# A change to a kernel

A Trainium2 kernel in raw Bass. Each change is traced through the code before it is run; then its result is given, and at the end why.

## The inputs

From the reference program:

~~~python
D_MODEL = 1024
BATCH = 1
SEQ = 1024
DEPTH = 1
DEC_BATCH = 8
DEC_SEQ = 8
PAST_LEN = 1024
PAGE_SIZE = 128
SB_HEADS = 8
SB_HEAD_DIM = 64
SB_WIDTH = SB_HEADS * SB_HEAD_DIM
Q_BLOCK = 128
SB_BIAS_INIT = -6.0
SSM_INNER = D_MODEL
SSM_HEAD_DIM = 64
SSM_HEADS = SSM_INNER // SSM_HEAD_DIM
SSM_GROUPS = 2
SSM_STATE = 128
CONV_WIDTH = 4
SSM_CHUNK = 128
CONV_DIM = SSM_INNER + 2 * SSM_GROUPS * SSM_STATE
PEER_HEADS = 8
PEER_KEYS = 128
PEER_EXPERTS = PEER_KEYS * PEER_KEYS
PEER_KEY_DIM = 256
PEER_TOPK = 16
PEER_TOKEN_BLOCK = 128
EPS = 1e-6
IN_SPLIT_SIZES = (SB_WIDTH, SB_WIDTH, SB_WIDTH, SSM_INNER, CONV_DIM, SSM_HEADS, D_MODEL, D_MODEL)
IN_PROJ_COLS = 3 * SB_WIDTH + SSM_INNER + CONV_DIM + SSM_HEADS + 2 * D_MODEL
kernel_name = 'hybrid_stickbreak_ssd_peer_decode_step'
~~~

The reference program's inputs, by name, type and shape:

~~~text
x_prompt: float32 [1, 1024, 1024]
x_sample: float32 [8, 8, 1024]
cache_k: float32 [1, 80, 128, 8, 64]
cache_v: float32 [1, 80, 128, 8, 64]
state_conv: float32 [1, 8, 3, 1536]
state_ssm: float32 [1, 8, 16, 64, 128]
page_table: int32 [8, 8]
c_prompt: float32 [1, 1024]
c_sample: float32 [8, 1024]
norm1_w: float32 [1, 1024]
norm2_w: float32 [1, 1024]
w_ada: float32 [1, 1024, 6144]
b_ada: float32 [1, 6144]
w_in: float32 [1, 1024, 6160]
sb_bias: float32 [1, 8]
conv_w: float32 [1, 4, 1536]
conv_b: float32 [1, 1536]
dt_bias: float32 [1, 16]
a_log: float32 [1, 16]
d_skip: float32 [1, 16]
ssm_norm_w: float32 [1, 1024]
w_br_attn: float32 [1, 512, 1024]
w_br_ssm: float32 [1, 1024, 1024]
w_out: float32 [1, 1024, 1024]
peer_w_query: float32 [1, 1024, 2048]
peer_keys1: float32 [1, 128, 128]
peer_keys2: float32 [1, 128, 128]
peer_u: float32 [1, 16384, 1024]
peer_v: float32 [1, 16384, 1024]
norm_f_w: float32 [1024]
~~~

## The kernel

This version passes the check below. Parts that the changes do not touch are left out, as marked.

~~~python
from contextlib import ExitStack, contextmanager
import numpy as np
import concourse.bass as bass
from concourse import mybir
ALU = mybir.AluOpType
ACT = mybir.ActivationFunctionType
AX = mybir.AxisListType
F32 = mybir.dt.float32
F16 = mybir.dt.float16
I32 = mybir.dt.int32
U32 = mybir.dt.uint32
P = 128
D = 1024
KC = D // P
# ... lines 15 to 35 left out
GRP = 4
NGRP = NK // GRP
# ... lines 38 to 42 left out
FULL = EH * TOPK
BLOCKS = 2
NROWS = BLOCKS * FULL
# ... lines 46 to 70 left out
    def __init__(self, eng, sem, passed=None):
        self.eng, self.sem, self.passed, self.base, self.n = eng, sem, passed, 0, 0
# ... lines 73 to 102 left out
    same = r // LS == q // LS
# ... lines 104 to 111 left out
def build(nc, a):
    with ExitStack() as top:
        taken = []
        def sem(name):
            taken.append(nc.alloc_semaphore(name=name))
            return taken[-1]
# ... lines 118 to 153 left out
        s["row_v"], s["row_u"] = keep("row_v", [P, NROWS], U32), keep("row_u", [P, NROWS], U32)
        s["row_gate"], s["row_coef"] = keep("row_gate", [P, NROWS]), keep("row_coef", [P, NROWS])
# ... lines 156 to 158 left out
                nc.sbuf_tensor("onehot_space", [P, 7 * SUB * NK], F16) as s["onehots"], \
# ... lines 160 to 180 left out
class Norm:
    def __init__(self, nc, sem, name, src, squares, s, psum, chunks=KC, rstd=None, splits=SPLITS):
# ... lines 183 to 197 left out
    def roots(self, act):
        for i, (t0, n) in enumerate(self.splits):
# ... lines 200 to 219 left out
    def vector(self, dve):
        for i, (t0, n) in enumerate(self.splits):
# ... lines 222 to 252 left out
class Sweep:
    def __init__(self, nc, ctx, sem, name, tops, ring, spare=()):
        self.tops, self.ring = tops, ring
# ... lines 256 to 264 left out
    def load_turn(self, eng, turn, per, k, src):
        if not isinstance(turn, int) or turn * per + k >= self.ring:
# ... lines 267 to 270 left out
    def vector(self, dve, turn, per, k, first=0):
# ... lines 272 to 274 left out
        out = self.tops[:, n:n + 1] if isinstance(n, int) else self.tops[:, bass.ds(n, 1)]
        dve.tensor_reduce(out, self.buf[k % self.ring], AX.X, ALU.max, apply_absolute_value=True).then_inc(self.swept, 1)
class Turned:
# ... lines 278 to 280 left out
        self.rows = ctx.enter_context(nc.sbuf_tensor(name + "_rows", [P, 2, D], F32))
# ... lines 282 to 288 left out
        at = k * self.FILLS + fill
# ... lines 290 to 298 left out
    def scalar(self, act, turn, per, k, fill, first=0):
        at, slot = k * self.FILLS + fill, k % 2
# ... lines 301 to 305 left out
        if fill == self.FILLS - 1:
            act.wait_ge(self.taken, turn * (per * self.FILLS) + at + 1 + len(self.banks))
            n = turn * per + (first + k)
            to = self.a["u_rows"][n] if isinstance(n, int) else self.a["u_rows"][bass.ds(n, 1)].rearrange(
# ... lines 310 to 358 left out
def product(pe, bank, left, right, first, last):
    for x, parts in ((0, (0, 1)), (1, (0,))):
        for q, (t0, n) in enumerate(SPLITS):
# ... lines 362 to 369 left out
def ada_phase(nc, a, s, sem):
# ... lines 371 to 373 left out
    with ExitStack() as ctx:
        ring = ctx.enter_context(nc.sbuf_tensor("ada_ring", [P, MOD_FIRST, KC, P], F32))
        cond = ctx.enter_context(nc.sbuf_tensor("cond", [P, KC, N], F32))
        rows = ctx.enter_context(nc.sbuf_tensor("mod_rows", [N, MOD_FIRST, P], F32))
# ... lines 378 to 382 left out
        x_in = [sem(f"x_in{k}") for k in range(2)]
# ... lines 384 to 389 left out
        with nc.Block() as block:
            @block.sync
            def _(sp):
# ... lines 393 to 400 left out
                for k in range(KC):
                    sp.dma_start(s["x"][:, k, :], a["x"][:, k, :]).then_inc(x_in[k * 2 // KC], 16)
# ... lines 403 to 406 left out
            def _(act):
                act.wait_ge(small_in, 48)
                act.activation(cond_act[:, :, :], cond[:, :, :], ACT.Silu).then_inc(cond_ready, 1)
                norm.scalar(act, x_in)
# ... lines 411 to 446 left out
def project_phase(nc, a, s, sem):
    TURNS = NCH // RING
    with ExitStack() as ctx:
        def sb(name, shape):
            return ctx.enter_context(nc.sbuf_tensor(name, shape, F32))
        ring, w_in = s["w_in"], s["w_in_loaded"]
# ... lines 453 to 491 left out
        with nc.Block() as block:
# ... lines 493 to 529 left out
            def _(pe):
                def turn(i, last, swept=None):
                    for u in range(RING):
# ... lines 533 to 535 left out
                        for k in range(KC):
                            if isinstance(i, int) and u == 0:
# ... lines 538 to 572 left out
            def _(act):
# ... lines 574 to 589 left out
                def take(i, func, row0, dest, swept, last=False):
                    for u in range(RING):
# ... lines 592 to 601 left out
                        for j, (t0, n) in enumerate(SPLITS):
# ... lines 603 to 621 left out
                with act.Fori(CH_X // RING, CH_G // RING) as i:
                    act.wait_ge(unit_ready, i + 1)
                    for u in range(RING):
                        b = u % 2
                        for j, (t0, n) in enumerate(SPLITS):
# ... lines 627 to 652 left out
            def _(dve):
# ... lines 654 to 666 left out
                def take_scales(i):
                    scales.take(dve, link.link, i)
                    if isinstance(i, int) and i == 0:
# ... lines 670 to 729 left out
                def set_unit(i):
                    dve.wait_ge(banks_free, i * (RING * NS) + 2 * NS)
                    if isinstance(i, int) and i == 0:
# ... lines 733 to 771 left out
def attend_phase(nc, a, s, sem):
    with ExitStack() as ctx:
# ... lines 774 to 847 left out
        V_LOAD_AT = {step: k for k, step in enumerate((*range(1, 9), *range(13, 21)))}
        V_SWEEP_AT = {step: k for k, step in enumerate((*range(3, 11), *range(16, 24)))}
        assert len(V_LOAD_AT) == len(V_SWEEP_AT) == V_PASS and V_PASS % GRP == 0
        def rounds(eng, body):
            for u in range(2):
                body(0, u)
            with eng.Fori(1, HEADS // 2) as i:
                for u in range(2):
                    body(i, u)
        with nc.Block() as block:
            @block.sync
            def _(sp):
                def load_pages(c, part):
                    for q in range(part * NSEQ // 2, (part + 1) * NSEQ // 2):
                        for j in range(NPAGE):
                            at = q * NPAGE + j
                            page = sp.value_load(pages[0:1, at:at + 1], min_val=0, max_val=POOL - 1)
                            part_of = slice(c, c + 1) if isinstance(c, int) else bass.ds(c, 1)
                            src = a["cache_k"][bass.ds(page, 1), :, part_of, :].rearrange("o p c k -> (o p) (c k)")
                            sp.dma_start(kp[:, q, j, :], src).then_inc(k_in[part], 16)
                def load(h, u):
                    row = h * HD if isinstance(h, int) else bass.ds(h * HD, HD)
                    rows = slice(row, row + HD) if isinstance(h, int) else row
# ... lines 871 to 897 left out
            def _(pool):
                def fetch(h, u):
                    cols = bass.ds(h * HD, HD) if not isinstance(h, int) else slice(h * HD, h * HD + HD)
                    pool.tensor_copy(v[:, u, :, :], s["v_tok"][:, 0:TILES, cols]).then_inc(v_ready, 1)
                def fetch_pages(c, part):
                    cols = slice(c * P, (c + 1) * P) if isinstance(c, int) else bass.ds(c * P, P)
# ... lines 904 to 1065 left out
            def _(dve):
# ... lines 1067 to 1113 left out
                def sample(i, u, n):
                    if isinstance(i, int) and u == 0:
                        new_part(n)
                    z = zp[:, :].rearrange("p (j r) -> p j r", r=P)
                    at = SLOTS_OF_FIRST if isinstance(i, int) else SLOTS
# ... lines 1119 to 1122 left out
                    if step == at["soften"]:
                        dve.wait_ge(s_logged, i + 1)
                        if isinstance(i, int):
                            dve.wait_ge(new_ready, 2)
                        heads = slice(2 * i, 2 * i + 2) if isinstance(i, int) else bass.ds(i * 2, 2)
# ... lines 1128 to 1138 left out
                def head(i, u):
                    base = i * (2 * NSTEP) + u * NSTEP
                    bias = bias_v[:, u:u + 1]
                    dve.tensor_copy(bias, s["par"][:, bass.ds(i * 2 + (u + W_SB), 1)] if not isinstance(i, int) else
# ... lines 1143 to 1200 left out
            def _(act):
# ... lines 1202 to 1206 left out
                def keep_scores(i):
                    act.wait_ge(zp_done, i * 2 + 2)
                    at = slice(i, i + 1) if isinstance(i, int) else bass.ds(i, 1)
# ... lines 1210 to 1228 left out
                def take_past(i):
                    act.wait_ge(o_turned, i + 1)
                    at = slice(i, i + 1) if isinstance(i, int) else bass.ds(i, 1)
# ... lines 1232 to 1237 left out
                def sample(i, u, n):
                    first = isinstance(i, int) and u == 0
# ... lines 1240 to 1247 left out
                    at = SLOTS_OF_FIRST if isinstance(i, int) else SLOTS
# ... lines 1249 to 1257 left out
                def load_v(i, k):
                    g = i * (V_PASS // GRP) + k // GRP
                    src = a["v"][g, :, k % GRP, :] if isinstance(i, int) else a["v"][
                        bass.ds(g, 1), :, k % GRP, :].rearrange("o p d -> p (o d)")
                    v_sweep.load_turn(act, i, V_PASS, k, src)
                def head(i, u):
                    base = i * (2 * NSTEP) + u * NSTEP
                    bias = bias_a[:, u:u + 1]
                    act.copy(bias, s["par"][:, bass.ds(i * 2 + (u + W_SB), 1)] if not isinstance(i, int) else
# ... lines 1267 to 1300 left out
                    for half in range(2):
                        cols = slice(half * HALF, (half + 1) * HALF)
                        act.dma_start(a["o"][bass.ds(at, HD) if not isinstance(i, int) else slice(at, at + HD), cols],
# ... lines 1304 to 1306 left out
                rounds(act, head)
# ... lines 1308 to 1351 left out
        ring = sb("ada_rest", [P, RING, KC, P])
# ... lines 1353 to 1695 left out
def merge_phase(nc, a, s, sem):
    with ExitStack() as ctx:
# ... lines 1698 to 1727 left out
        with nc.Block() as block:
# ... lines 1729 to 1736 left out
            def _(sp):
# ... lines 1738 to 1758 left out
                sp.dma_start(a["x_mid"], x[:, :, :]).then_inc(x_out, 16)
                sp.wait_ge(x_out, 16)
            @block.tensor
            def _(pe):
# ... lines 1763 to 1767 left out
                with pe.Fori(0, KC // 2) as i:
                    for u in range(2):
                        pe.wait_ge(br_in[u], (i + 1) * 64)
                        for j, (t0, n) in enumerate(SPLITS):
# ... lines 1772 to 1778 left out
                        for j, (t0, n) in enumerate(SPLITS):
# ... lines 1780 to 1788 left out
                with pe.Fori(0, KC // 2) as i:
                    for u in range(2):
                        pe.wait_ge(out_in[u], (i + 1) * 16)
                        pe.wait_ge(mix_taken, i * 2 + u + 1)
                        for j, (t0, n) in enumerate(SPLITS):
# ... lines 1794 to 1815 left out
            def _(dve):
# ... lines 1817 to 1830 left out
                with dve.Fori(0, KC // 2) as i:
                    for u in range(2):
                        dve.wait_ge(br_in[u], (i + 1) * 64)
                        for j, (t0, n) in enumerate(SPLITS):
# ... lines 1835 to 1844 left out
                with dve.Fori(0, KC // 2) as i, link.turns(i, KC // 2, 2):
                    for u in range(2):
# ... lines 1847 to 1851 left out
                        src = [(t0, ps[:, u * NS + j, 0:min(n, SEQ - t0)]) for j, (t0, n) in enumerate(SPLITS)]
# ... lines 1853 to 1859 left out
def query_phase(nc, a, s, sem):
    with ExitStack() as ctx:
# ... lines 1862 to 1887 left out
        with nc.Block() as block:
# ... lines 1889 to 1913 left out
            def _(pe):
                def queries(c, beside=None):
# ... lines 1916 to 1920 left out
                    for q, (t0, n) in enumerate(SPLITS):
# ... lines 1922 to 1933 left out
                def scores(c):
                    pe.wait_ge(q_taken, 4 + (c + 1) * NS)
                    for b, (t0, t1) in enumerate(BANK):
# ... lines 1937 to 1951 left out
            def _(act):
                def take(c):
                    if c >= 2:
                        act.wait_ge(sc_done, (c - 1) * 3)
                    for q, (t0, n) in enumerate(SPLITS):
# ... lines 1957 to 1985 left out
            def _(dve):
                link = Chain(dve, chain)
                def take(c):
                    if c >= 2:
                        dve.wait_ge(sc_out[c % 2], 16 * (c // 2))
                    for b, (t0, t1) in enumerate(BANK):
# ... lines 1992 to 2072 left out
    def chunk(self, per=1, off=0, to=1):
        n = (self.n + off) // to * per
        return n if self.i is None else self.i * (TURN // to * per) + n
def dots_phase(nc, a, s, sem):
    with ExitStack() as ctx:
# ... lines 2078 to 2096 left out
        row_dot = sb("row_dot", [P, NROWS])
# ... lines 2098 to 2133 left out
        w_in, g_in = sem("first_w_in"), sem("first_g_in")
        v_hi, v_split, weighed, a_hi, a_split = (
# ... lines 2136 to 2165 left out
        assert sum(ROWS_FIRST) + (DENSE - 1) * sum(ROWS_TURN) + sum(ROWS_TAIL) == NROWS, (
            sum(ROWS_FIRST), sum(ROWS_TURN), sum(ROWS_TAIL))
        with nc.Block() as block:
# ... lines 2169 to 2209 left out
            def _(pool):
                for n in range(NROWS):
# ... lines 2212 to 2219 left out
            def _(pe):
# ... lines 2221 to 2247 left out
                def dots(at, beside=None):
                    pe.wait_ge(u_split, at.chunk(off=1))
                    for q, (t0, n) in enumerate(DSPLITS):
# ... lines 2251 to 2287 left out
            def _(act):
# ... lines 2289 to 2295 left out
                def gelu(at, beside=None):
# ... lines 2297 to 2299 left out
                    for q, (t0, n) in enumerate(DSPLITS):
# ... lines 2301 to 2335 left out
                def lead_a(j):
                    act.wait_ge(weighed, j + 1)
# ... lines 2338 to 2372 left out
                for x in range(TAIL):
# ... lines 2374 to 2389 left out
                    if x == TAIL - 2:
                        lead_v(1)
                        lead_v(GRP - 1)
                        act.wait_ge(row_dotted, NROWS)
                        act.activation(row_dot[:, :], row_dot[:, :], ACT.Gelu_apprx_tanh).then_inc(row_acted, 1)
            @block.vector
            def _(dve):
# ... lines 2397 to 2423 left out
                def select(t, piece):
# ... lines 2425 to 2461 left out
                    if piece == 10:
# ... lines 2463 to 2466 left out
                        for n, (by, op) in enumerate(((4, ALU.logical_shift_right), (15, ALU.bitwise_and),
# ... lines 2468 to 2552 left out
                rows = iter(range(NROWS))
# ... lines 2554 to 2584 left out
                    dot_rows(ROWS_FIRST[x])
                for t in range(DENSE - 1):
                    for x in range(HALF_TURN):
                        rest(body(None, t, x))
                        if x == 0:
                            gate_rest(t)
                        if x in ONEHOT_AT:
                            onehots(t, ONEHOT_AT[x])
                        if 0 < x < 14:
                            select(BLOCKS + t + 1, x - 1)
                        dot_rows(ROWS_TURN[x])
                for x in range(TAIL):
                    at = tail(x)
                    if at.n + 2 < NK:
                        rest(at)
                    if x == 0:
                        gate_rest(DENSE - 1)
                    if x in ONEHOT_LAST:
                        onehots(DENSE - 1, ONEHOT_LAST[x])
                    dot_rows(ROWS_TAIL[x])
                def rest_v(at, j):
                    dve.wait_ge(v_hi, at + 1)
                    dve.scalar_tensor_tensor(group["v_part"](1, j), group["v"][:, j, :],
                                             units[:, V_SCALE:V_SCALE + 1], group["v_part"](0, j), ALU.mult,
                                             ALU.subtract).then_inc(v_split, 1)
                def weigh(j):
                    if j == 0:
                        dve.wait_ge(g_in, 16)
                        dve.wait_ge(w_in, 32)
                    x = group["w"][:, :, j, :]
                    dve.tensor_tensor(x, x, by_block(group["g"][:, j, :]), ALU.mult).then_inc(weighed, 1)
                def rest_a(j):
                    dve.wait_ge(a_hi, j + 1)
                    dve.scalar_tensor_tensor(by_block(group["a"][:, 1, j, :]), group["w"][:, :, j, :],
                                             units[:, A_SCALE:A_SCALE + 1], by_block(group["a"][:, 0, j, :]), ALU.mult,
                                             ALU.subtract).then_inc(a_split, 1)
                rest_v(0, 0)
                for j in range(GRP):
                    weigh(j)
                rest_v(1, 1)
                rest_v(2, GRP - 1)
                rest_v(3, 2)
                for j in range(GRP):
                    rest_a(j)
                dve.wait_ge(row_acted, 1)
                dve.tensor_tensor(s["row_coef"][:, :], row_dot[:, :], s["row_gate"][:, :], ALU.mult)
def sums_phase(nc, a, s, sem):
    with ExitStack() as ctx:
        def sb(name, shape, dt=F32):
            return ctx.enter_context(nc.sbuf_tensor(name, shape, dt))
        group = s["first"]
        w = [group["w"], sb("w_groups", [P, NTB, GRP, TB])]
        gl = group["g"]
        v = [group["v"], sb("v_group", [P, GRP, D])]
        v16_odd = sb("v_parts", [P, 2, GRP, D], F16)
        a16 = [group["a"], sb("act_parts", [P, 2, GRP, TD], F16)]
        def v_part(r, x, j):
            return v16_odd[:, x, j, :] if r else group["v_part"](x, j)
        RR = 5
        spare = sb("rows_in", [P, RR - 1, D])
        row = [s["rstd"][:, 0:D]] + [spare[:, r, :] for r in range(RR - 1)]
        sum_unit = sb("sum_unit", [P, 1])
        BANKS, HELD = 4, 4
        ps = ctx.enter_context(nc.psum_tensor("totals_ps", [P, BANKS + HELD, 512], F32))
        back_ps = ps[:, BANKS, :]
        row_in = [sem(f"row_in{r}") for r in range(RR)]
        row_added = sem("row_added")
        back_done, back_taken, held_taken = sem("back_done"), sem("back_taken"), sem("held_taken")
        w_in = [sem(f"wt_in{r}") for r in range(2)]
        v_in = [sem(f"v_in{r}") for r in range(2)]
        g_in = sem("g_in")
        weighed, a_hi, a_split, v_hi, v_split = (
            sem("weighed"), sem("a_hi"), sem("a_split"), sem("v_hi"), sem("v_split"))
        sum_done, sum_taken, chain = sem("sum_done"), sem("sum_taken"), sem("sums_chain")
        acc, units = s["acc"], s["units"]
        PER = KC * ND
        EVERY = PER // HELD
        MOVED = PER - HELD
        WORKED = NGRP - 2
        big = [s["h"][:, :, TD + x * P:TD + (x + 1) * P] for x in range(BLOCKS)]
# ... lines 2665 to 2671 stand in the diff
            sem("y_final"), sem("y_out"), sem("dense_gated"), sem("rows_gated"))
        squares_added, rows_squared, rows_folded = sem("squares_added"), sem("rows_squared"), sem("rows_folded")
        squares = s["onehots"][:, 0:6 * TD].bitcast(F32).rearrange("p (r t) -> p r t", t=TD)
        row_squares = s["onehots"][:, 2 * GRP * TD:4 * GRP * TD].bitcast(F32)[:, 0:KC * (SEQ - TD + TS)]
        row_squares = row_squares.rearrange("p (k t) -> p k t", k=KC)
        norm = Norm(nc, sem, "norm_f", acc, squares, s, ps[:, BANKS:BANKS + NS, :],
                    splits=((TD, T - TD), *DSPLITS))
        def square_of(k):
            return squares[:, 1 + (k + 1) % 2 if k else 0, :]
        x_slots = [s["u"][:, :, :, :].rearrange("p j k e -> p (j k e)"), s["scores"],
                   spare[:, :, :].rearrange("p r d -> p (r d)")]
        def x_of(k):
            return x_slots[k // 3][:, k % 3 * T:(k % 3 + 1) * T]
        def flat(x):
            return x.rearrange("p (b t) -> p b t", t=TB)
        def held(at):
            return at % EVERY == EVERY - 1
        def bank(at):
            return BANKS + at // EVERY if held(at) else (at - at // EVERY) % BANKS
        def rounds(eng, turn, first=0):
            for r in range(2 * first):
                turn(r, r % 2, r // 2)
            with eng.Fori(first, LOOPS) as i:
                for r in range(2):
                    turn(i * 2 + r, r, i)
            turn(LAST - 1, 0, LOOPS)
            turn(LAST, 1, LOOPS)
        with nc.Block() as block:
            @block.sync
            def _(sp):
                def load_v(g, r):
                    sp.dma_start(v[r][:, :, :], a["v"][g]).then_inc(v_in[r], 16)
                def load_w(g, r):
                    cols = slice(g * GRP, (g + 1) * GRP) if isinstance(g, int) else bass.ds(g * GRP, GRP)
                    sp.dma_start(w[r].rearrange("p b e t -> p b (e t)"),
                                 a["w"][:, :, cols, :].rearrange("b p e t -> p b (e t)")).then_inc(w_in[r], 16)
                def load_g(g):
                    cols = slice(g * GRP, (g + 1) * GRP) if isinstance(g, int) else bass.ds(g * GRP, GRP)
                    sp.dma_start(gl[:, :, :], a["g"][cols, :, :].rearrange("e p t -> p e t")).then_inc(g_in, 16)
# ... lines 2711 to 2716 stand in the diff
                    for k in range(KC):
                        if k == 0:
# ... lines 2719 to 2732 stand in the diff
                        return
                    sp.wait_ge(v_split, g * GRP + GRP)
                    load_v(g + 2, r)
                    sp.wait_ge(a_split, g * GRP + GRP)
                    load_w(g + 2, r)
                rounds(sp, turn)
                for k in range(KC):
                    sp.wait_ge(y_ready, k + 1)
                    sp.dma_start(a["y_out"][:, k, :], acc[:, k, :]).then_inc(y_out, 16)
                sp.wait_ge(y_out, 16 * KC)
            @block.tensor
            def _(pe):
                def back(b):
                    pe.wait_ge(row_added, 1 + FULL * (b // 2 + 1))
                    if b > 0:
                        pe.wait_ge(back_taken, b)
                    else:
                        pe.wait_ge(held_taken, 1)
                    const = s["const"]
                    for n in range(4):
                        k = b % 2 * 4 + n
                        mm = pe.transpose(back_ps[:, n * P:(n + 1) * P], big[b // 2][:, k, :], const[:, C_ID:C_ID + P])
                    mm.then_inc(back_done, 1)
                def total(g, r, i):
                    pe.wait_ge(v_split, g * GRP + GRP)
                    pe.wait_ge(a_split, g * GRP + GRP)
                    for m in range(KC):
                        for q, (t0, n) in enumerate(DSPLITS):
                            at = m * ND + q
                            if not held(at):
                                pe.wait_ge(sum_taken, g * MOVED + at - at // EVERY + 1)
                            begins = not held(at) or isinstance(g, int) and g == 0
                            ends = not held(at) or isinstance(g, int) and g == LAST
                            for j in range(GRP):
                                mm = triple(pe, ps[:, bank(at), 0:n],
                                            lambda x: v_part(r, x, j)[:, m * P:(m + 1) * P],
                                            lambda y: a16[r][:, y, j, t0:t0 + n], begins and j == 0,
                                            ends and j == GRP - 1)
                            mm.then_inc(sum_done, 1)
                            if isinstance(g, int) and g == LAST and m in (2, 3):
                                back(m * ND - 4 + q)
                pe.sem_inc(sum_done, PER)
                rounds(pe, total, 1)
                pe.wait_ge(back_taken, BACKS)
                pe.wait_ge(held_taken, NS)
                ones = s["const"][:, C_ONE:C_ONE + P]
                pe.wait_ge(rows_folded, 2)
                for k in range(2):
                    mm = pe.matmul(norm.psum[:, 0, 0:T - TD], ones, row_squares[:, k, :], start=(k == 0),
                                   stop=(k == 1))
                mm.then_inc(norm.summed, 1)
                for k in (0, *range(DVE_ADDS + 1, KC)):
                    if k == 0:
                        pe.wait_ge(squares_added, DVE_ADDS)
                    else:
                        pe.wait_ge(norm.squared, k + 1)
                    for q, (t0, n) in enumerate(DSPLITS):
                        mm = pe.matmul(norm.psum[:, 1 + q, 0:n], ones, square_of(k)[:, t0:t0 + n], start=(k == 0),
                                       stop=(k == KC - 1))
                        if k == KC - 1:
                            mm.then_inc(norm.summed, 1)
            @block.scalar
            def _(act):
                def lead_v(r, j):
                    act.activation(v_part(r, 0, j), v[r][:, j, :], ACT.Copy,
                                   scale=units[:, V_SCALE:V_SCALE + 1]).then_inc(v_hi, 1)
                def lead_a(g, r, j):
                    act.wait_ge(weighed, g * GRP + j + 1)
                    act.activation(flat(a16[r][:, 0, j, :]), w[r][:, :, j, :], ACT.Copy,
                                   scale=units[:, A_SCALE:A_SCALE + 1]).then_inc(a_hi, 1)
                def parts(g, r, i):
                    act.wait_ge(sum_done, g * PER)
                    act.wait_ge(v_in[r], i * 16 + 16 * r)
                    for j in range(GRP):
                        lead_v(r, j)
                    for j in range(GRP):
                        lead_a(g, r, j)
                def turn(g, r, i):
                    if not isinstance(g, int) or g < LAST:
                        parts(g + 1, 1 - r, i + r)
                act.sem_inc(v_hi, GRP)
                act.sem_inc(a_hi, GRP)
                for r in range(2):
                    act.wait_ge(s["g_out"][r], 16 * NK // 2)
                rounds(act, turn)
                def take_back(b):
                    act.wait_ge(back_done, b + 1)
                    x = back_ps.rearrange("p (k t) -> p k t", t=P)
                    k = slice(b % 2 * 4, (b % 2 + 1) * 4)
                    act.copy(big[b // 2][:, k, :], x).then_inc(back_taken, 1)
                def square(k):
                    act.wait_ge(dense_gated, k + 1)
                    if k > 2:
                        act.wait_ge(squares_added, k - 2)
                    act.activation(square_of(k), acc[:, k, 0:TD], ACT.Square).then_inc(norm.squared, 1)
                act.wait_ge(weighed, NGRP * GRP)
                square(0)
                square(1)
                take_back(0)
                take_back(1)
                square(2)
                take_back(2)
                take_back(3)
                square(3)
                act.wait_ge(rows_gated, 1)
                act.wait_ge(sum_done, NGRP * PER)
                act.activation(row_squares, acc[:, :, TD:T], ACT.Square).then_inc(rows_squared, 1)
                for k in range(4, KC):
                    square(k)
                norm.roots(act)
            @block.vector
            def _(dve):
                link = Chain(dve, chain)
                def weigh(g, r, i, js):
                    for j in js:
                        if j == 0:
                            dve.wait_ge(w_in[r], i * 16 + 16)
                            dve.wait_ge(g_in, g * 16)
                        x = w[r][:, :, j, :]
                        dve.tensor_tensor(x, x, flat(gl[:, j, :]), ALU.mult).then_inc(weighed, 1)
                def rest_v(g, r, js):
                    for j in js:
                        dve.wait_ge(v_hi, g * GRP + j + 1)
                        dve.scalar_tensor_tensor(v_part(r, 1, j), v[r][:, j, :], units[:, V_SCALE:V_SCALE + 1],
                                                 v_part(r, 0, j), ALU.mult, ALU.subtract).then_inc(v_split, 1)
                def rest_a(g, r, js):
                    for j in js:
                        dve.wait_ge(a_hi, g * GRP + j + 1)
                        dve.scalar_tensor_tensor(flat(a16[r][:, 1, j, :]), w[r][:, :, j, :],
                                                 units[:, A_SCALE:A_SCALE + 1], flat(a16[r][:, 0, j, :]),
                                                 ALU.mult, ALU.subtract).then_inc(a_split, 1)
                def add(g, m):
                    for q, (t0, n) in enumerate(DSPLITS):
                        at = m * ND + q
                        if held(at) and g < LAST:
                            continue
                        dve.wait_ge(sum_done, (g + 1) * PER + at + 1)
                        x = acc[:, m, t0:t0 + n]
                        if g == 0 or held(at):
                            ins = dve.tensor_scalar(x, ps[:, bank(at), 0:n], sum_unit[:, :], None, ALU.mult)
                        else:
                            ins = dve.scalar_tensor_tensor(x, ps[:, bank(at), 0:n], sum_unit[:, :], x, ALU.mult,
                                                           ALU.add)
                        ins.then_inc(held_taken if held(at) else sum_taken, 1)
                def add_row(n):
                    dve.wait_ge(row_in[n % RR], 16 * (n // RR + 1))
                    dve.wait_ge(row_added, n + 1)
# ... lines 2880 to 2889 stand in the diff
                        rest_v(n, o, range(GRP))
                    if m == KC // 2 + 2:
                        rest_a(n, o, range(GRP))
# ... lines 2893 to 2903 stand in the diff
                                add_row(x)
                        if more:
                            if m < 2:
                                weigh(n, o, k, (2 * m, 2 * m + 1))
                            elif m < 4:
                                rest_v(n, o, (2 * m - 4, 2 * m - 3))
                            elif m < 6:
                                rest_a(n, o, (2 * m - 8, 2 * m - 7))
                        add(g, m)
                        if g == LAST:
                            gated(m)
                            if m == ROWS_GATED:
                                gated_rows()
                            if 1 < m < 2 + DVE_ADDS:
# ... lines 2918 to 2924 stand in the diff
                    dve.scalar_tensor_tensor(to, to, s["mod"][:, 5 * KC + k, 0:1], x_of(k)[:, 0:TD], ALU.mult,
# ... lines 2926 to 2931 stand in the diff
                    for k in range(KC):
                        to = acc[:, k, TD:SEQ]
                        dve.scalar_tensor_tensor(to, to, s["mod"][:, 5 * KC + k, 0:1], x_of(k)[:, TD:SEQ],
                                                 ALU.mult, ALU.add)
                    link.wait(link.base + link.n)
                    for k in range(KC):
                        to = acc[:, k, SEQ:T]
                        ins = dve.tensor_tensor(to, to, x_of(k)[:, SEQ:T], ALU.add)
                    ins.then_inc(rows_gated, 1)
                def add_squares(k):
                    dve.wait_ge(norm.squared, k + 1)
                    if k > 1:
                        dve.wait_ge(squares_added, k - 1)
                    total = square_of(0)
                    dve.tensor_tensor(total, total, square_of(k), ALU.add).then_inc(squares_added, 1)
                for done in (weighed, v_split, a_split):
                    dve.sem_inc(done, GRP)
                dve.sem_inc(sum_taken, BANKS)
                link.mark(dve.tensor_tensor(sum_unit[:, :], units[:, A_UNIT:A_UNIT + 1],
                                            units[:, V_UNIT:V_UNIT + 1], ALU.mult))
                link.link(dve.memset(acc[:, :, TD:T], 0.0))
                dve.sem_inc(row_added, 1)
                for g in range(NGRP):
                    turn(g, g % 2, g // 2)
                norm.vector(dve)
                for k in range(KC):
                    x = acc[:, k, :]
                    dve.scalar_tensor_tensor(x, x, s["par"][:, W_NF + k:W_NF + k + 1], s["rstd"][:, :], ALU.mult,
                                             ALU.mult).then_inc(y_ready, 1)
            @block.gpsimd
# ... lines 2962 to 2967 stand in the diff
                    pool.indirect_dma_start(
                        row[n % RR], None, a["v"].rearrange("g p j d -> (g p j) d"),
                        bass.IndirectOffsetOnAxis(s["row_v"][:, n:n + 1], axis=0)).then_inc(row_in[n % RR], 16)
                for n in range(NROWS):
                    fetch_row(n)
                pool.wait_ge(rows_squared, 1)
                for i, n in enumerate((4, 2)):
                    if i > 0:
                        pool.wait_ge(rows_folded, i)
                    to = row_squares[:, 0:n, :]
                    pool.tensor_tensor(to, to, row_squares[:, n:2 * n, :], ALU.add).then_inc(rows_folded, 1)
OUTS = {
    "y_out": (P, KC, T), "k_out": (4, P, T), "v_out": (T, AW), "conv_out": (P, 12, 1 + NSEQ, CW - 1),
    "ssm_out": (1 + NSEQ, NST, D),
}
def chunked(w):
    k, m = w.shape
    return w.reshape(k // P, P, m // P, P).transpose(2, 1, 0, 3)
def channels(v):
    return v.reshape(-1, P).T
def wide(v):
    return np.broadcast_to(v[None, :], (P, v.size))
def laid_out(i):
    x = np.concatenate([i["x_prompt"][0], i["x_sample"].reshape(TS, D)])
    c = np.concatenate([i["c_prompt"], i["c_sample"]])
    w = i["w_in"][0]
    ends = np.cumsum([0, AW, AW, AW, D, CONV, SH, D, D])
    q, k, v, z, xbc, dt, ga, gs = (w[:, ends[n]:ends[n + 1]] for n in range(8))
    par = np.concatenate([
        channels(i["norm1_w"][0]), channels(i["norm2_w"][0]), channels(i["norm_f_w"]),
        channels(i["ssm_norm_w"][0]), channels(np.repeat(i["d_skip"][0], SP_)), channels(i["b_ada"][0]),
        wide(i["sb_bias"][0]), channels(i["conv_b"][0]),
        i["conv_w"][0].reshape(CW, 12, P).transpose(2, 1, 0).reshape(P, 12 * CW),
        wide(i["dt_bias"][0]), wide(i["a_log"][0]),
    ], axis=1)
    return {
        "const": constants(),
        "par": par,
        "x": x.T.reshape(KC, P, T).transpose(1, 0, 2),
        "cond": c.T.reshape(KC, P, 1 + NSEQ).transpose(1, 0, 2),
        "w_ada": chunked(i["w_ada"][0]),
        "w_in": chunked(np.concatenate([q, k, z, xbc, ga, gs], axis=1)),
        "w_v": v.reshape(KC, P, AW).transpose(1, 0, 2),
        "w_dt": dt.reshape(KC, P, SH).transpose(1, 0, 2),
        "state_conv": i["state_conv"][0].reshape(NSEQ, CW - 1, 12, P).transpose(3, 2, 0, 1),
        "state_ssm": i["state_ssm"][0].reshape(NSEQ, D, NST).transpose(0, 2, 1),
        "pages": i["page_table"].reshape(1, NSEQ * NPAGE),
        "cache_k": i["cache_k"][0].reshape(POOL, PAGE, 4, P).transpose(0, 3, 2, 1),
        "cache_v": i["cache_v"][0].reshape(POOL, PAGE, AW),
        "w_attn": chunked(i["w_br_attn"][0]),
        "w_ssm": chunked(i["w_br_ssm"][0]),
        "w_out": chunked(i["w_out"][0]),
        "w_query": chunked(i["peer_w_query"][0]),
        "keys": np.stack([i["peer_keys1"][0].T, i["peer_keys2"][0].T], axis=1),
        "u": i["peer_u"][0].reshape(NK, NK, KC, P).transpose(1, 3, 2, 0),
        "v": i["peer_v"][0].reshape(NK, NGRP, GRP, D).transpose(1, 0, 2, 3),
    }
SCRATCH = {"proj": (NCH, P, T), "o": (AW, T), "x_mid": (P, KC, T), "w": (NTB, P, NK, TB)}
def kernel(**inputs):
    import concourse.bacc as bacc
    from concourse.bass_utils import run_bass_kernel_spmd
    nc = bacc.Bacc("TRN2", target_bir_lowering=False, num_devices=1)
    arrays, a = {}, {}
    for name, v in laid_out({k: np.asarray(v) for k, v in inputs.items()}).items():
        arrays[f"in_{name}"] = np.ascontiguousarray(v)
        a[name] = nc.dram_tensor(f"in_{name}", v.shape, mybir.dt.from_np(v.dtype), kind="ExternalInput").ap()
    for name, shape in OUTS.items():
        a[name] = nc.dram_tensor(name, shape, F32, kind="ExternalOutput").ap()
    for name, shape in SCRATCH.items():
        a[name] = nc.dram_tensor(f"tmp_{name}", shape, F32, kind="Internal").ap()
    build(nc, a)
    r = run_bass_kernel_spmd(nc, [arrays], core_ids=[0]).results[0]
    y = r["y_out"].transpose(2, 1, 0).reshape(T, D)
    k = r["k_out"].reshape(AW, T).T
    v = r["v_out"]
    conv = r["conv_out"].transpose(2, 3, 1, 0).reshape(1 + NSEQ, CW - 1, CONV)
    ssm = r["ssm_out"].transpose(0, 2, 1).reshape(1 + NSEQ, SH, SP_, NST)
    return (
        y[None, :SEQ], y[SEQ:].reshape(NSEQ, LS, D),
        k[:SEQ].reshape(1, 1, SEQ, HEADS, HD), v[:SEQ].reshape(1, 1, SEQ, HEADS, HD),
# ... lines 3048 to 3051 left out
~~~

## The check

Each version is built for the chip and then run in the instruction-level simulator with its race detector on. The run must end, and the outputs must be finite and agree with the reference within bounds. A version can fail by a data race, a semaphore race, a deadlock, NaN or inf, wrong values, a read of memory that it has not written, or a refusal by the build. The simulator fills memory that was never written with NaN and refuses most reads of bytes that still belong to an earlier tile. The race detector takes semaphore waits and drains, with what follows from them, as order. Queue order serves between TensorE's matmuls and transposes, except in the row-tile case below; on another engine it does not order a compute instruction's write after an earlier compute instruction's read, whatever the distance. It also counts as data races, when nothing orders them, two engines on one PSUM bank and 32-partition quadrant, reads included; two matmuls from different row tiles of one tiling mode into one bank and quadrant; and two Pool instructions in which different Q7 cores both read or both write the same 16 partitions, the cores being counted from each operand's start partition. A wait on an engine's compute instruction covers its earlier compute instructions. Most reads of SBUF or PSUM bytes last written under another tensor's name are refused, padding included.

## Change 1, to the kernel above

~~~diff
--- before.py
+++ after.py
@@ -2665,7 +2665,8 @@
         BACKS = BLOCKS * 2
         LAST = NGRP - 1
         LOOPS = (NGRP - 2) // 2
-        x_in = sem("x_in2")
+        x_in, x_late_in = sem("x_in2"), sem("x_late_in")
+        X_LATE = 6
         ROWS_GATED = 3
         DVE_ADDS = 5
         y_ready, y_out, dense_gated, rows_gated = (
@@ -2711,6 +2712,8 @@
                 sp.sem_inc(w_in[0], 16)
                 for r in range(2):
                     sp.wait_ge(s["g_out"][r], 16 * NK // 2)
+                sp.wait_ge(weighed, GRP)
+                load_g(1)
                 load_w(1, 1)
                 load_v(1, 1)
                 def load_x():
@@ -2719,14 +2722,17 @@
                             sp.wait_ge(v_split, LAST * GRP)
                         if k == 3:
                             sp.wait_ge(a_split, LAST * GRP)
-                        if k == 6:
+                        if k == X_LATE:
                             sp.wait_ge(row_added, 1 + NROWS)
-                        sp.dma_start(x_of(k), a["x_mid"][:, k, :]).then_inc(x_in, 16)
+                        sp.dma_start(x_of(k), a["x_mid"][:, k, :]).then_inc(x_in if k < X_LATE else x_late_in, 16)
                 def turn(g, r, i):
                     if isinstance(g, int) and g == LAST:
                         return
-                    sp.wait_ge(weighed, g * GRP + GRP)
-                    load_g(g + 1)
+                    if isinstance(g, int) and g == 0:
+                        sp.wait_ge(weighed, 2 * GRP)
+                    else:
+                        sp.wait_ge(weighed, g * GRP + GRP)
+                        load_g(g + 1)
                     if isinstance(g, int) and g == LAST - 1:
                         load_x()
                     if isinstance(g, int):
@@ -2880,10 +2886,7 @@
                     to, x = big[n // FULL], row[n % RR].rearrange("p (k d) -> p k d", d=P)
                     dve.scalar_tensor_tensor(to, x, s["row_coef"][:, n:n + 1], to, ALU.mult,
                                              ALU.add).then_inc(row_added, 1)
-                def first_turn(m, rows, n, o, k):
-                    for at, x in enumerate(rows):
-                        if 2 + at * (KC - 2) // len(rows) == m:
-                            add_row(x)
+                def first_turn(m, n, o, k):
                     if m == KC // 2:
                         weigh(n, o, k, range(GRP))
                     if m == KC // 2 + 1:
@@ -2893,11 +2896,11 @@
                 def turn(g, r, i):
                     more = g < LAST
                     n, o, k = g + 1, 1 - r, i + r
-                    rows = range(NROWS * g // WORKED, NROWS * (g + 1) // WORKED) if g < WORKED else ()
+                    rows = range(NROWS * (g - 1) // WORKED, NROWS * g // WORKED) if 0 < g <= WORKED else ()
                     for m in range(KC):
                         if g == 0:
                             add(g, m)
-                            first_turn(m, rows, n, o, k)
+                            first_turn(m, n, o, k)
                             continue
                         for at, x in enumerate(rows):
                             if at * KC // len(rows) == m:
@@ -2918,7 +2921,9 @@
                                 add_squares(m - 1)
                 def gated(k):
                     if k == 0:
-                        dve.wait_ge(x_in, 16 * KC)
+                        dve.wait_ge(x_in, 16 * X_LATE)
+                    if k == X_LATE:
+                        dve.wait_ge(x_late_in, 16 * (KC - X_LATE))
                     dve.wait_ge(held_taken, (k + 1) // 2)
                     dve.wait_ge(sum_taken, BANKS + LAST * MOVED + (k + 1) * ND - (k + 1) // 2)
                     to = acc[:, k, 0:TD]
@@ -2926,6 +2931,7 @@
                                              ALU.add).then_inc(dense_gated, 1)
                 def gated_rows():
                     dve.wait_ge(back_taken, BACKS)
+                    dve.wait_ge(x_late_in, 16 * (KC - X_LATE))
                     own = acc[:, :, SEQ:T].rearrange("p k (q l) -> p k q l", l=LS)
                     gate = s["mod"][:, 5 * KC:6 * KC, 1:].unsqueeze(3).to_broadcast([P, KC, NSEQ, LS])
                     link.mark(dve.tensor_tensor(own, own, gate, ALU.mult))
@@ -2962,6 +2968,7 @@
             def _(pool):
                 for r in range(2):
                     pool.wait_ge(s["g_out"][r], 16 * NK // 2)
+                pool.wait_ge(weighed, 2 * GRP)
                 def fetch_row(n):
                     if n >= RR:
                         pool.wait_ge(row_added, n - RR + 1 + 1)
~~~

### Trace

1. The diff, hunk by hunk.
 - Semaphores: `x_in` is joined by `x_late_in`, with `X_LATE = 6`.
 - Sync preamble: `wait_ge(weighed, GRP)` and `load_g(1)` now stand before `load_w(1, 1)`. This touches `gl`, `g_in` and `weighed`.
 - `load_x`: chunks 6 and 7 increment `x_late_in` instead of `x_in`.
 - Sync `turn`: for an int g equal to 0 it waits `weighed >= 2 * GRP` and loads no g. Otherwise it waits and calls `load_g(g + 1)` as before.
 - `first_turn`: loses its row additions.
 - Vector `turn`: the row ranges move one turn later, to g = 1..WORKED.
 - `gated` and `gated_rows`: the x waits are split.
 - Pool: `wait_ge(weighed, 2 * GRP)` before the first row fetch.

2. Constants. `big` covers BLOCKS = 2. "keys" and "v" are reshaped with NK and NGRP = NK // GRP, and GRP = 4. PEER_KEYS = 128 gives NK = 128, so NGRP = 32, LAST = 31, LOOPS = 15 and WORKED = 30.

3. The semaphores split for x. Chunks 0..5 raise `x_in` to 96, which is `16 * X_LATE`. Chunks 6 and 7 raise `x_late_in` to 32, which is `16 * (KC - X_LATE)`. Each wait asks for the full sum of its semaphore, so a partial count cannot satisfy it. `gated_rows` runs at m = 3, after `gated(0)` waited for `x_in`, and itself waits for `x_late_in` before reading `x_of(6)` and `x_of(7)`. `gated(6)` waits again. Every chunk is covered.

4. Do the later rows still end in time? At g = 1 the range is 0..NROWS // 30, and at g = 30 it ends at `NROWS * 30 // 30`, which is NROWS; turn 31 has none. The sync engine's wait for `1 + NROWS` in `load_x` at turn 30 is met by Vector's turn 30. That turn needs `load_g(31)`, issued before `load_x()`, and w and v of group 31, issued in sync turn 29 by `load_w(g + 2, r)` and `load_v(g + 2, r)`. PE reaches `back` only in total(31), and Vector's turn 30 does not need total(31) to finish. No cycle here.

5. Does Pool's new wait close a cycle? `weighed` starts with `sem_inc(done, GRP)`, so 4, and weigh(1) takes it to 8. That weigh runs in Vector turn 0 at m = KC // 2. Turn 0 no longer calls `add_row`, so Vector does not need Pool before Pool's wait is met. This is what removing the additions from `first_turn` paid for. No hang.

6. Sync preamble. `sp.wait_ge(weighed, GRP)` is met by Vector's `sem_inc` of 4. Then `load_g(1)` issues DMA A: it writes all of `gl` and adds 16 to `g_in`. Group 0 was weighed in the earlier phase, in whose code `weigh(j)` reads `group["g"]`. The single buffer `gl` may then hold group 1 until weigh(1) is over.

7. Does the turn for group 0 skip its own load? The guard is `if isinstance(g, int) and g == 0`. The caller is `rounds(sp, turn)`, and `rounds` has `first=0` by default. With first = 0, `for r in range(2 * first)` runs no trip. The next line is `with eng.Fori(first, LOOPS) as i`, with `turn(i * 2 + r, r, i)`. There i is a loop value at run time, not a Python int; the code's other guards treat Fori values that way, such as `slice(...) if isinstance(g, int) else bass.ds(...)`. The only int calls on this engine are `turn(LAST - 1, 0, LOOPS)` and `turn(LAST, 1, LOOPS)`, that is 30 and 31.

8. A cross-check on that reading: after `load_x` stands `if isinstance(g, int):` followed by `return`. An int call for g = 0 would leave before `load_v(g + 2, r)` and never load group 2. So this engine's turn is written for group 0 inside the loop. The new guard is dead code, and the `else` arm serves trip i = 0, r = 0.

9. Sync stream by hand.
 - Preamble: DMA A, `load_g(1)`, then `load_w(1, 1)` and `load_v(1, 1)`.
 - Trip 0, r = 0: wait `weighed >= 4`, already met; `load_g(0 + 1)` is DMA B, writing the same bytes of `gl` and adding 16 to `g_in`. Then the v and w loads of group 2.
 - Trip 0, r = 1: wait `weighed >= 8`, then `load_g(2)` is DMA C.
 - Middle trip i = 7, r = 0: wait 60, `load_g(15)`.
 - Last, turn(30): wait 124, `load_g(31)`.

 So `g_in` receives 32 increments of 16 where weigh(31) asks for 31.

10. Is B ordered after A? Between them sync waits for nothing that follows from A: no `g_in` wait stands on that engine, and `weighed >= 4` comes from the initial `sem_inc`. Both share one issuing queue, but the Trainium skill's DMA page says that two DMAs through one engine are not ordered in their writes, and that only the completion semaphore orders them. Two writes of `gl` are therefore unordered, on every schedule.

11. What Vector sees. weigh(1) waits `g_in >= 1 * 16`. With A and B both in flight, the DMA page's warning about two DMAs on one semaphore applies: 16 can be made up of parts of each. Even where A alone supplies it, B may write `gl` while weigh(1) reads it. The value is the same data, but the accesses are unordered.

12. Next trip. weigh(2) in Vector turn 1, at m = 0, waits `g_in >= 32`, which A and B already supply. DMA C for group 2 starts only once `weighed >= 8`, so weigh(2) can read group 1's gates, or race with C. The lag then carries on: weigh(n) is satisfied by the load of group n - 1. Wrong values would follow, and the count on `g_in` also allows a semaphore race, but the first conflicting access is already B against A.

13. Forecast. Legality, space and waits of the remaining hunks raise nothing: they add semaphores only, and the moved rows keep their slots behind `row_in` and `row_added`. The certain fault is the duplicated `load_g(1)`, since the int test never holds in the Fori. It is met first as two unordered DMA writes of `gl`. Behind it stand the ambiguous `g_in` wait, the reads in weigh(1) and weigh(2) racing with later loads, and stale gate values. A data race is the expected report, with a semaphore race on `g_in` as the closest alternative.

Verdict before the run: it fails with a data race (chance of passing: 3 in 100).

### Result

The version failed with a data race.

~~~text
RaceCondition: Single-core race (core 0)
WRITE(onehot_space) without proper synchronization with prior op WRITE(onehot_space) that updates g_in to 16, but this WRITE only waited on g_in >= 0 since its last clear or decrement (1 increments before that are not counted). Both are SDMA packets (numbered per (queue, engine) ring, over the whole run, in the order their producers registered them): prior is packets on HWDGE queue of SP (qSPDynamicHW) engines 0,1,2,3,4,5,6,7,8,9,10,11,12,13,14,15 (#589 on engine 0); current is packets on HWDGE queue of SP (qSPDynamicHW) engines 0,1,2,3,4,5,6,7,8,9,10,11,12,13,14,15 (#592 on engine 0): same ri [cut]
Prior Instruction I-27353 :  SP DMACopy wait:S[weighed]>=4 out=[dt.float32@onehot_space_set:[[7168, 128], [832, 4], [1, 832]]] in=[dt.float32@tmp_g_set+425984:[[832, 128], [106496, 4], [1, 832]]] queue=qSPDynamicHW mode=Copy oob_is_err=True cce_op=AluOpType.bypass single_packet=False ant_dge_precooked=True  update:S[g_in]+=16
Current Instruction I-27376 :  SP DMACopy out=[dt.float32@onehot_space_set:[[7168, 128], [832, 4], [1, 832]], R64[SP_bcreg0_lo:SP_bcreg0_hi]] in=[dt.float32@tmp_g_set:R[SP_tmp_27374][[832, 128], [106496, 4], [1, 832]], R64[SP_bcreg0_lo:SP_bcreg0_hi]] queue=qSPDynamicHW mode=Copy oob_is_err=True cce_op=AluOpType.bypass single_packet=False ant_dge_precooked=True  update:S[g_in]+=16
~~~

## Trying a fix

Steps 7 to 10 found this: I-27353 is the preamble's `load_g(1)`, behind `weighed >= 4`, and I-27376 is its repeat in the Fori trip, writing `gl` in `onehot_space` unordered. Group 0 needs an int turn, whose `return` must not skip the loads of groups 2 and 3.

~~~diff
--- before.py
+++ after.py
@@ -2736,5 +2736,4 @@
                     if isinstance(g, int) and g == LAST - 1:
                         load_x()
-                    if isinstance(g, int):
                         return
                     sp.wait_ge(v_split, g * GRP + GRP)
@@ -2742,5 +2741,5 @@
                     sp.wait_ge(a_split, g * GRP + GRP)
                     load_w(g + 2, r)
-                rounds(sp, turn)
+                rounds(sp, turn, 1)
                 for k in range(KC):
                     sp.wait_ge(y_ready, k + 1)
~~~

Turns 0 and 1 become int calls and the Fori covers groups 2 to 29. Turn 0 waits for 8 and loads no gates, turn 1 loads group 2, so `g_in` gets 31 increments and each `gl` write follows the previous weigh. Both int turns still load v and w; turn 30 returns after `load_x()`. Vector reaches `weigh(1)` without Pool, so the wait for 8 closes no cycle. The remaining risk is a fault in the x split or moved rows that the race hid. Chance of passing: 88 in 100.

The patched version passed the check.

The run confirms that the int calls for groups 0 and 1 clear the race; it was not run on a chip. The patch cures the fault: one load of group 1's gates remains, and 31 increments of `g_in` match the 31 that weigh(31) asks for. It gives up no part of the change, whose wait for `2 * GRP` now holds group 2's v and w loads behind weigh(1). No run tested the x split or the moved rows alone.

## Why change 1 failed

The rule that decides is on the Trainium skill's DMA page: one queue does not order two DMAs' writes; the completion semaphore does, and sync waits on no `g_in` between the two loads. Before the change, the loop's load of group 1 was the only one. The reported pair writes equal bytes. The surplus increment is the chip's harm: weigh(2)'s wait for 32 is met without group 2's load, so stale gates are possible there, depending on timing (not run).

The trace in hindsight. The forecast was right, and by the real cause. Step 7 decided it, by seeing that `first=0` sends group 0 through the `Fori`; steps 9 and 10 turned that into two unordered writes of `gl`. The result settles that pair.

Step 2 misnames an array: the printed code reshapes "u" and "v" with NK, while "keys" is stacked from two transposes; its constants stand. The recount agrees with step 9: 1 + 30 + 1 = 32 increments against 31 asked for; trip i = 7, r = 0 is g = 14, waiting for 60; turn(30) waits for 124.

The faults of steps 11 and 12, an ambiguous `g_in` wait and stale gates, are not run. Step 12's "Wrong values would follow" is too strong: they can follow, where DMA C lands after weigh(2) has read `gl`. The patched version has neither: its loads number 31, and group 2's load follows `weighed >= 8`, hence weigh(1)'s `g_in` wait.

To carry over. When a load is hoisted in front of a loop and its old place is skipped by an `isinstance(g, int)` test, check that the call for that index really receives a Python int on that engine, and count the increments of the load's semaphore against its waits.
